# A change to a kernel

A Trainium2 kernel in raw Bass. Each change is traced through the code before it is run; then its result is given, and at the end why.

## The inputs

From the reference program:

~~~python
D_MODEL = 2048
BATCH = 1
SEQ = 512
DEPTH = 1
CHUNK = 64
D_CONV = 1024
CONV_WIDTH = 3
CONV_GROUPS = 16
D_SSM = 1024
SSM_GROUP = 16
N_SSM_GROUPS = D_SSM // SSM_GROUP
SSM_STATE = 64
DT_MIN = 1e-3
DT_MAX = 1e-1
N_EXPERTS = 16
N_EXPERT_GROUPS = 4
EXPERTS_PER_GROUP = N_EXPERTS // N_EXPERT_GROUPS
TOP_K = 2
D_FF = 1024
ROW_BLOCK = 128
LN_EPS = 1e-5
ALPHA = (2 * DEPTH) ** 0.25
BETA = (8 * DEPTH) ** -0.25
D_IN_PROJ = 3 * D_CONV + D_SSM + 2 * D_MODEL
kernel_name = "hybrid_conv_s5_moe_deepnorm"
~~~

The reference program's inputs, by name, type and shape:

~~~text
x: float32 [1, 512, 2048]
in_g: float32 [2048]
in_b: float32 [2048]
w_in: float32 [1, 2048, 8192]
conv_w: float32 [1, 3, 1024]
w_out_a: float32 [1, 1024, 2048]
ssm_a_re: float32 [1, 64, 64]
ssm_a_im: float32 [1, 64, 64]
ssm_log_dt: float32 [1, 64]
ssm_b_re: float32 [1, 64, 64, 16]
ssm_b_im: float32 [1, 64, 64, 16]
ssm_c_re: float32 [1, 64, 16, 64]
ssm_c_im: float32 [1, 64, 16, 64]
ssm_d: float32 [1, 1024]
w_glu: float32 [1, 1024, 4096]
w_o: float32 [1, 2048, 2048]
ln1_g: float32 [1, 2048]
ln1_b: float32 [1, 2048]
ln2_g: float32 [1, 2048]
ln2_b: float32 [1, 2048]
w_router: float32 [2048, 16]
b_router: float32 [16]
w_gate: float32 [1, 16, 2048, 1024]
w_up: float32 [1, 16, 2048, 1024]
w_down: float32 [1, 16, 1024, 2048]
~~~

## The kernel

This version passes the check below. Parts that the changes do not touch are left out, as marked.

~~~python
import math
import numpy as np
import concourse.bass as bass
from concourse import mybir
from contextlib import ExitStack
F32 = mybir.dt.float32
F32R = mybir.dt.float32r
I32 = mybir.dt.int32
BF16 = mybir.dt.bfloat16
ALU = mybir.AluOpType
ACT = mybir.ActivationFunctionType
AX = mybir.AxisListType
P = 128
T = 512
D = 2048
# ... lines 16 to 18 left out
G, H, N = 64, 16, 64
E, EG, EP = 16, 4, 4
F = 1024
EPS = 1e-5
ALPHA = 2.0 ** 0.25
TT = T // P
KD = D // P
# ... lines 26 to 29 left out
NCH = T // STEP
GG = G // 2
HG = GG // 2
N_U, N_CONV, N_OA, N_G, N_GLU, N_WO = 8, 24, 8, 32, 16, 16
# ... lines 34 to 38 left out
Q_WO = Q_GLU + N_GLU
Q_MOE = Q_WO + N_WO
PB = 24
NBLK = E + (2 * T - E) // P
# ... lines 43 to 45 left out
RM = 4
# ... lines 47 to 53 left out
class Link:
    def __init__(self, eng, sem):
        self.eng, self.sem, self.n = eng, sem, 0
    def go(self, ins):
        self.n += 1
        ins.then_inc(self.sem, 1)
    def wait(self):
        self.eng.wait_ge(self.sem, self.n)
    def link(self, ins):
        self.go(ins)
        self.wait()
# ... lines 65 to 68 left out
def tokens_by(pe, o, x_hi, x_lo, w_hi, w_lo, first, last):
    pe.matmul(o, lhsT=x_hi, rhs=w_hi, start=first, stop=False)
    pe.matmul(o, lhsT=x_lo, rhs=w_hi, start=False, stop=False)
    return pe.matmul(o, lhsT=x_hi, rhs=w_lo, start=False, stop=last)
def build_trunk(nc, x, in_g, in_b, w_in, conv_w, w_out_a, ssm_a_re, ssm_a_im, ssm_log_dt,
# ... lines 74 to 76 left out
    with ctx:
# ... lines 78 to 88 left out
        mx_hi = at("mx_hi", [P, KD, T], 64, F32R)
        mx_lo = at("mx_lo", [P, KD, T], 96, F32R)
# ... lines 91 to 109 left out
        W = at("W", [P, 2, HG, STEP + 1, H], 128)
# ... lines 111 to 129 left out
        x1 = at("x1", [P, TT, D], 128)
        lng1 = at("lng1", [P, D], 160)
        lnb1 = at("lnb1", [P, D], 168)
        x1T = at("x1T", [P, 2, KD, P], 176)
        lgT = at("lgT", [E, TT, P], 192)
        wr = at("wr", [P, KD, E], 196)
# ... lines 136 to 140 left out
        brb = at("brb", [P, E], 198)
        eio = at("eio", [P, 3, E], 198.125)
        gio = at("gio", [P, EG], 198.375)
        R = at("R", [P, 24, TT, E], 198.5)
# ... lines 145 to 147 left out
        xg_hi = at("xg_hi", [P, KD, P], 104, F32R)
        xg_lo = at("xg_lo", [P, KD, P], 112, F32R)
# ... lines 150 to 156 left out
        xr = at("xr", [P, TT, D], 0)
        lng2 = at("lng2", [P, D], 128)
        lnb2 = at("lnb2", [P, D], 136)
# ... lines 160 to 168 left out
        ident = small("ident", [P, P])
# ... lines 170 to 173 left out
        mv = small("mv", [P, TT, 2])
        rstd = small("rstd", [P, TT])
        nmr = small("nmr", [P, TT])
        tmp4 = small("tmp4", [P, TT])
        bst = small("bst", [P, TT, 4, 6])
        tab = small("tab", [P, 32], I32)
# ... lines 180 to 183 left out
        ahead = small("ahead", [P, 4])
        zeros = small("zeros", [P, NBLK + 1], I32)
        tokid = small("tokid", [P, TT], I32)
        assert base + place[0] * KB <= nc.sbuf_usable_end, (base + place[0] * KB, nc.sbuf_usable_end)
# ... lines 188 to 193 stand in the diff
        sg_d = nc.dram_tensor("sg_d", [2 * D, T], F32).ap()
        kp_d = nc.dram_tensor("kp_d", [GG, 2, H, 15 * H], F32).ap()
        y_d = nc.dram_tensor("y_d", [DS, STEP, NCH], F32).ap()
        x1_d = nc.dram_tensor("x1_d", [T, D], F32).ap()
        tok_d = nc.dram_tensor("tok_d", [(NBLK + 1) * P, 1], I32).ap()
        yb_d = nc.dram_tensor("yb_d", [NBLK * P, D], F32).ap()
        def sem(name):
            return ctx.enter_context(nc.semaphore(name))
# ... lines 202 to 205 left out
        s_used = sem("piece_used")
# ... lines 207 to 218 left out
        s_sq = sem("root_ready")
        s_rs = sem("row_scale_ready")
        s_xn = sem("rows_normalised")
        s_xm = sem("rows_scaled")
        s_rows = [sem(f"rows_ready{i}") for i in range(TT)]
# ... lines 224 to 238 left out
        s_bst = sem("ln1_statistics")
# ... lines 240 to 260 left out
        s_ysl = sem("ys_lo_ready")
        s_gin = sem("glu_inputs_loaded")
        s_sgt = sem("glu_gate_ready")
        s_gm = sem("mixed_ready")
# ... lines 265 to 270 stand in the diff
        s_x1c = sem("x1T_copied")
        s_log = sem("logits_done")
        s_lgt = sem("logits_copied")
        s_lgx = sem("logits_transposed")
        s_lgc = sem("logits_taken")
# ... lines 276 to 294 left out
        s_out = sem("output_stored")
# ... lines 296 to 300 left out
        def piece_rows(w, k0, nk, c0, nc_):
            return w[k0 * P:(k0 + nk) * P, bass.ds(c0, nc_)].rearrange("(k p) n -> p k n", p=P)
# ... lines 303 to 307 left out
        def _(sp):
            for t in range(TT):
                sp.dma_start(xin[:, t, :], x[0, t * P:(t + 1) * P, :]).then_inc(s_x[t], 16)
            def load(q, s, nk, src):
                sp.wait_ge(s_lo, q - RAW + 1)
                sp.dma_start(raw_v(s, nk), src).then_inc(s_raw[s], 16)
# ... lines 314 to 316 left out
            sp.dma_start(nat[:, 0, :], ssm_a_re[0].rearrange("(g r) n -> g (r n)", r=2)).then_inc(s_prm, 16)
            sp.dma_start(nat[:, 1, :], ssm_a_im[0].rearrange("(g r) n -> g (r n)", r=2)).then_inc(s_prm, 16)
            sp.dma_start(ldt[:], ssm_log_dt[0].rearrange("(g r) -> g r", r=2)).then_inc(s_ldt, 16)
            for c, b_ in enumerate((ssm_b_re, ssm_b_im)):
                sp.dma_start(braw[:, c, :, :], b_[0].rearrange("(g r) n h -> (r n) g h", r=2)).then_inc(s_prm, 16)
# ... lines 322 to 325 left out
            sp.dma_start(dnat[:], ssm_d[0].rearrange("(g q) -> g q", q=2 * H)).then_inc(s_prm, 16)
            sp.dma_start(cwn[:], conv_w[0].rearrange("w (a p) -> (w a) p", p=P)).then_inc(s_prm, 16)
            sp.wait_ge(s_const, 4)
            sp.dma_start(tok_d.rearrange("(p b) o -> p (b o)", p=P), zeros[:]).then_inc(s_zero, 16)
# ... lines 330 to 335 left out
            with sp.Fori(0, N_G // RAW) as r:
# ... lines 337 to 341 left out
            with sp.Fori(0, N_WO // RAW) as r:
                for i in range(RAW):
                    load(Q_WO + r * RAW + i, i, 4, piece_rows(w_o2, 4 * i, 4, r * 512, 512))
            def expert_piece(i, e):
# ... lines 346 to 351 left out
                if not isinstance(row, int):
                    row = sp.snap(row)
                return rows[bass.ds(row, 2 * P), c:c + 1024].rearrange("(k p) n -> p k n", p=P)
            def load_expert(q, i, e):
                s = i % RAWM
                if q is not None:
                    sp.wait_ge(s_lo, q - RAWM + 1)
                sp.dma_start(expert_raw(s).rearrange("p (k n) -> p k n", k=2), expert_piece(i % PB, e))\
                  .then_inc(s_rawm[s], 16)
            for i in range(RAW):
                load_expert(Q_MOE + i + RAWM - RAW, i, 0)
            sp.wait_ge(s_x1t, 4 * TT)
            sp.wait_ge(s_x1o, 16 * TT)
            for i in range(RAW, RAWM):
                load_expert(None, i, 0)
            def this_block(b, e):
                for i in range(RAWM, PB):
                    load_expert(Q_MOE + b * PB + i, i, e)
            def next_block(b, e):
                for i in range(PB, PB + RAWM):
                    load_expert(Q_MOE + b * PB + i, i, e)
            with sp.Fori(0, E - 1) as b:
                this_block(b, b)
                next_block(b, b + 1)
            sp.wait_ge(s_tab, 1)
            blocks = sp.value_load(tab[0:1, NBLK + 1:NBLK + 2], min_val=E, max_val=NBLK)
# ... lines 378 to 385 stand in the diff
                    sp.dma_start(xr[:, i, :], x1_d[i * P:(i + 1) * P, :]).then_inc(s_xr[i], 16)
# ... lines 387 to 392 stand in the diff
            lk.link(pool.memset(ident[:], 0.0))
            pool.affine_select(out=ident[:], in_=ident[:], compare_op=ALU.not_equal, fill=1.0, base=0,
                               pattern=[[-1, P]], channel_multiplier=1).then_inc(s_const, 1)
            pool.memset(zeros[:], 0).then_inc(s_const, 1)
            pool.memset(zrow[:], 0.0).then_inc(s_const, 1)
# ... lines 398 to 403 stand in the diff
                add_shift(xin, lnb, t, t + 1)
            pool.wait_ge(s_ldt, 16)
            pool.tensor_copy(nat[:, 2, :].rearrange("g (r n) -> g r n", r=2),
                             ldt[:].unsqueeze(2).to_broadcast([GG, 2, N])).then_inc(s_nat, 1)
            for t in range(TT):
                pool.wait_ge(s_rows[t], 1)
# ... lines 410 to 458 left out
            with pool.Fori(0, 8) as j:
                pool.wait_ge(s_gm, j + 2)
                for n, (src, row) in enumerate(((ya_d, j * UC), (sg_d, j * UC), (sg_d, j * UC + D))):
                    pool.dma_start(gin[:, n, :, :], src[bass.ds(row, UC), :]
                                   .rearrange("(c p) t -> p c t", p=P)).then_inc(s_gin, 16)
            pool.wait_ge(s_used, Q_WO)
            pool.wait_ge(s_x0o, 16 * TT)
            pool.dma_start(x1[:], x0_d.rearrange("(t p) d -> p t d", p=P)).then_inc(s_res, 16)
            pool.dma_start(lng1[:], ln1_g[0].partition_broadcast(P)).then_inc(s_lnp[1], 16)
            pool.dma_start(lnb1[:], ln1_b[0].partition_broadcast(P)).then_inc(s_lnp[1], 16)
            pool.dma_start(wr[:], w_router.rearrange("(k p) e -> p k e", p=P)).then_inc(s_lnp[1], 16)
            pool.dma_start(brb[:], b_router.partition_broadcast(P)).then_inc(s_lnp[1], 16)
            pool.wait_ge(s_gm, 10)
            pool.wait_ge(s_ml, 8)
            lk.link(pool.iota(RI[:, 0, 0:NOVER + 1], pattern=[[1, NOVER + 1]], base=0, channel_multiplier=0))
# ... lines 474 to 480 stand in the diff
                for k in range(2):
                    pool.indirect_dma_start(
                        out=tok_d[:, :], out_offset=bass.IndirectOffsetOnAxis(ap=dest[:, t, k:k + 1], axis=0),
# ... lines 484 to 486 left out
            def gather(b):
# ... lines 488 to 491 left out
                pool.indirect_dma_start(
                    out=xg[:], out_offset=None, in_=x1_d[:, :],
                    in_offset=bass.IndirectOffsetOnAxis(ap=bidx[:], axis=0)).then_inc(s_xg, 16)
# ... lines 495 to 498 left out
            blocks = pool.value_load(tab[0:1, NBLK + 1:NBLK + 2], min_val=E, max_val=NBLK)
            for b in range(E, NBLK):
                with pool.If(blocks > b):
                    gather(b + 1)
            pool.wait_ge(s_used, blocks * PB + Q_MOE)
            pool.wait_ge(s_x1o, blocks * 32 + 16 * TT)
# ... lines 505 to 507 left out
            for t in range(TT):
                for k in range(2):
                    pool.indirect_dma_start(
                        out=yg[:, t, k, :], out_offset=None, in_=yb_d[:, :],
# ... lines 512 to 520 stand in the diff
            act.dma_start(lnb[:], in_b.partition_broadcast(P)).then_inc(s_lnp[0], 16)
            def root(n):
                act.wait_ge(s_var, n + 1)
            def normalise(buf, t, n):
                act.wait_ge(s_rs, n)
                act.activation(buf[:, t, :], buf[:, t, :], ACT.Identity, bias=nmr[:, t:t + 1],
                               scale=rstd[:, t:t + 1]).then_inc(s_xn, 1)
            def rows_hi(t):
                for b in range(4):
                    act.wait_ge(s_tr, 4 * t + b + 1)
                    act.activation(xT_hi[:, 4 * b:4 * b + 4, t * P:(t + 1) * P],
                                   sets[t % 2][:, b, :].rearrange("p (k n) -> p k n", k=4), ACT.Copy)\
                       .then_inc(s_trh, 1)
                act.dma_start(x0_d[t * P:(t + 1) * P, :], xin[:, t, :]).then_inc(s_x0o, 16)
            def hi(q, s, whi_=whi, r=RD):
                act.wait_ge(s_raw[s], raw_count(q, s))
                if not isinstance(q, int) or q >= r:
                    act.wait_ge(s_used, q - r + 1)
                act.activation(whi_[:, s % r, :], raw[:, s, :], ACT.Copy).then_inc(s_hi, 1)
            def hi_expert(b, i):
                act.wait_ge(s_rawm[i % RAWM], b * (16 * PB // RAWM) + 16 * (i // RAWM + 1))
                act.wait_ge(s_used, b * PB + (Q_MOE + i - RM + 1))
                act.activation(mhi[:, i % RM, :], expert_raw(i % RAWM), ACT.Copy).then_inc(s_hi, 1)
# ... lines 544 to 546 left out
            act.activation(ahead[:, 2:3], ident[:, 0:1], ACT.Copy).then_inc(s_yb, 1)
            for t in range(TT):
                root(t)
                act.activation(tmp4[:, t:t + 1], rstd[:, t:t + 1], ACT.Sqrt).then_inc(s_sq, 1)
                normalise(xin, t, t + 1)
# ... lines 552 to 558 left out
            def leave(rows, view_out, view_in, func, buf, earlier, stored):
# ... lines 560 to 564 left out
                act.dma_start(rows, buf).then_inc(stored, 16)
            def after(m):
# ... lines 567 to 569 left out
                if m < Q_U:
                    i, part = divmod(n, 3)
                    if part == 0:
                        act.wait_ge(s_used, m + 1)
                        act.wait_ge(s_cm, i)
                        act.activation(cx[:], dn[:, 2 * (n % 2):2 * (n % 2) + 2, :], ACT.Copy).then_inc(s_cx, 1)
                    if part == 2:
# ... lines 577 to 579 left out
                        act.activation(pa_hi[:, 2 * i:2 * i + 2, :], ct[:], ACT.Copy).then_inc(s_pah, 1)
                elif m < Q_OA:
                    i = n - 12
                    act.wait_ge(s_used, m + 1)
# ... lines 584 to 588 left out
                elif m < Q_G:
                    j = m - Q_OA
                    act.wait_ge(s_used, m + 1)
# ... lines 592 to 594 left out
                else:
                    j = n - 24
                    act.wait_ge(s_used, m + 1)
# ... lines 598 to 600 left out
            def c_ready():
                act.wait_ge(s_ctr, 1)
                for c in range(2):
                    for a in range(2):
                        for r in range(2):
                            rows = slice(r * N, (r + 1) * N)
                            last = act.activation(
# ... lines 608 to 610 left out
                            last.then_inc(s_cc, 1)
            def v_ready(half, c):
# ... lines 613 to 616 left out
                for b in range(4):
                    act.activation(V[:, c, 4 * b:4 * b + 4, :], ex[:, b, :], ACT.Copy).then_inc(s_v, 1)
            def chunk_inputs(half):
                act.wait_ge(s_bu, half + 1)
                for c in range(2):
                    for b in range(2):
                        act.activation(S[:, c, 8 * b:8 * b + 8, :], ex[:, 2 * c + b, :], ACT.Copy).then_inc(s_s, 1)
# ... lines 624 to 630 left out
            for q in range(Q_GLU):
# ... lines 632 to 639 left out
                if q >= Q_G:
                    half, rel = divmod(q - Q_G, 16)
# ... lines 642 to 651 left out
            for k in range(8):
                act.activation(ys_hi[:, k, :].rearrange("p (n j) -> p j n", j=STEP),
                               yraw[:, k, :].rearrange("p (j n) -> p j n", j=STEP), ACT.Copy).then_inc(s_ysh, 1)
# ... lines 655 to 658 left out
            with act.Fori(0, 4) as r:
                for i in range(2):
# ... lines 661 to 664 left out
                    act.wait_ge(s_used, j * 2 + (Q_GLU + 2))
                    act.wait_ge(s_gm, j + 2)
                    act.activation(sgt[:], (dn, ex)[i][:, 2:4, :], ACT.Sigmoid).then_inc(s_sgt, 1)
                    act.wait_ge(s_gm, j + 3)
                    act.activation(mx_hi[:, bass.ds(2 * j, 2), :], gm[:], ACT.Copy).then_inc(s_mh, 1)
            with act.Fori(0, 3) as r:
                for i in range(4):
# ... lines 672 to 688 stand in the diff
                    act.wait_ge(s_x1t, 4 * t + n + 1)
# ... lines 690 to 699 stand in the diff
                act.wait_ge(s_xt, n * 2 + half + 1)
                for c in range(2):
                    k = 8 * half + 4 * c
                    act.activation(xg_hi[:, k:k + 4, :], banks[:, c, :].rearrange("p (k n) -> p k n", k=4),
                                   ACT.Copy).then_inc(s_xh, 1)
            def block_half_out(b, half):
                cols = slice(1024 * half, 1024 * (half + 1))
                act.activation(ybl[:, cols].rearrange("p (c n) -> p c n", c=2), ex[:, 2 * half:2 * half + 2, :],
                               ACT.Copy).then_inc(s_yb, 1)
                act.wait_ge(s_yb, b * 2 + 2 + half)
                act.dma_start(yb_d[bass.ds(b * P, P), cols], ybl[:, cols]).then_inc(s_x1o, 16)
            def this_block(b):
                for i in range(RM, PB):
                    hi_expert(b, i)
                    if i == 11:
                        act.wait_ge(s_used, b * PB + (Q_MOE + 8))
                        act.wait_ge(s_hm, b * 2 + 1)
                        for c in range(2):
                            act.activation(sil[:, c * 512:(c + 1) * 512], dn[:, c, :], ACT.Silu)\
                               .then_inc(s_sil, 1)
                    if i == 19:
                        for c in range(2):
                            act.wait_ge(s_ht, b * 2 + c + 1)
                            act.activation(h_hi[:, 4 * c:4 * c + 4, :],
                                           dn[:, 2 + c, :].rearrange("p (k n) -> p k n", k=4), ACT.Copy)\
# ... lines 725 to 728 left out
                act.wait_ge(s_used, b * PB + (Q_MOE + 20))
                act.wait_ge(s_x1o, b * 32 + 16 * TT)
                block_half_out(b, 0)
            def next_block(b):
                for i in range(PB, PB + RM):
                    hi_expert(b, i)
            def block_out(b):
                act.wait_ge(s_used, b * PB + (Q_MOE + 24))
                block_half_out(b, 1)
            block_rows_hi(0, 0)
            block_rows_hi(0, 1, ex)
            with act.Fori(0, E - 1) as b:
                this_block(b)
                next_block(b)
                block_out(b)
            act.wait_ge(s_tab, 1)
            blocks = act.value_load(tab[0:1, NBLK + 1:NBLK + 2], min_val=E, max_val=NBLK)
# ... lines 746 to 766 stand in the diff
            link = lk.link
            tt, ts, stt = dve.tensor_tensor, dve.tensor_scalar, dve.scalar_tensor_tensor
            def lo(q, s, whi_=whi, wlo_=wlo, r=RD):
                dve.wait_ge(s_hi, q + 1)
                tt(wlo_[:, s % r, :], raw[:, s, :], whi_[:, s % r, :].bitcast(F32), ALU.subtract).then_inc(s_lo, 1)
            def lo_expert(b, i):
                dve.wait_ge(s_hi, b * PB + (Q_MOE + i + 1))
                tt(mlo[:, i % RM, :], expert_raw(i % RAWM), mhi[:, i % RM, :].bitcast(F32), ALU.subtract)\
                    .then_inc(s_lo, 1)
            def stats(buf, t):
                for c in range(4):
                    lk.go(dve.bn_stats(bst[:, t, c, :], buf[:, t, c * 512:(c + 1) * 512]))
                lk.wait()
                link(dve.bn_aggr(mv[:, t, :], bst[:, t, :, :]))
            def row_scale(sl, n):
                ts(rstd[:, sl], mv[:, sl, 1], EPS, None, ALU.add).then_inc(s_var, 1)
                dve.wait_ge(s_sq, n)
                link(dve.reciprocal(nmr[:, sl], tmp4[:, sl]))
                link(tt(tmp4[:, sl], rstd[:, sl], nmr[:, sl], ALU.mult))
                link(tt(tmp4[:, sl], tmp4[:, sl], nmr[:, sl], ALU.mult))
                link(ts(tmp4[:, sl], tmp4[:, sl], -0.5, 1.5, ALU.mult, ALU.add))
                link(tt(rstd[:, sl], nmr[:, sl], tmp4[:, sl], ALU.mult))
                stt(nmr[:, sl], mv[:, sl, 0], -1.0, rstd[:, sl], ALU.mult, ALU.mult).then_inc(s_rs, 1)
            def scale_rows(buf, gain, t, n):
                dve.wait_ge(s_xn, n)
                tt(buf[:, t, :], buf[:, t, :], gain[:], ALU.mult).then_inc(s_xm, 1)
            def shift_rows(buf, shift, t, n):
                dve.wait_ge(s_xm, n)
                tt(buf[:, t, :], buf[:, t, :], shift[:], ALU.add).then_inc(s_rows[t], 1)
            def rows_lo(t):
                for b in range(4):
                    dve.wait_ge(s_trh, 4 * t + b + 1)
                    tt(xT_lo[:, 4 * b:4 * b + 4, t * P:(t + 1) * P],
                       sets[t % 2][:, b, :].rearrange("p (k n) -> p k n", k=4),
# ... lines 801 to 844 left out
            def parameters_1():
# ... lines 846 to 848 left out
                dve.tensor_copy(dgv[:], ex[0:2 * H, 0, 3 * GG:4 * GG]).then_inc(s_pcp, 1)
                dve.tensor_copy(cw[:], ex[:, 0, 4 * GG:4 * GG + 24].rearrange("p (w a) -> p a w", w=3)).then_inc(s_pcp, 1)
# ... lines 851 to 906 left out
            def times_a(dst, src, half, op, done=None):
# ... lines 908 to 912 left out
                lk.wait()
# ... lines 914 to 924 left out
            def w_steps(half, steps, done=None):
                for d in steps:
                    if d == 0:
# ... lines 928 to 930 left out
                        lk.wait()
                    else:
                        times_a(W[:, :, :, d, :], W[:, :, :, d - 1, :], half, ALU.subtract, done)
            def block_diagonal(half):
# ... lines 935 to 938 left out
                lk.wait()
# ... lines 940 to 942 left out
            def advance(half, power, dst, src, nb, done=None):
# ... lines 944 to 951 left out
                lk.wait()
# ... lines 953 to 966 left out
            def pad_k(half):
# ... lines 968 to 972 left out
                lk.wait()
                tt(kpd[:, :, 7, :], kpd[:, :, 7, :], dsk[:, half * HG:(half + 1) * HG, :], ALU.add)\
                    .then_inc(s_kp, 1)
            def conv_after(m):
# ... lines 977 to 979 left out
                if part == 1:
                    dve.wait_ge(s_cx, i + 1)
                    dve.wait_ge(s_used, m + 1)
                    tt(cv[:, :, 2:], b2, cx[:], ALU.mult).then_inc(s_cm, 1)
                    dve.wait_ge(s_cm, i + 1)
                    for k in range(CONV_WIDTH):
# ... lines 986 to 990 left out
                        lk.wait()
                if part == 2:
                    dve.wait_ge(s_used, m + 1)
# ... lines 994 to 998 left out
            for q in range(Q_GLU):
# ... lines 1000 to 1014 left out
                if q >= Q_G:
                    half, rel = divmod(q - Q_G, 16)
                    if rel == 1:
# ... lines 1018 to 1020 left out
                        else:
                            dve.wait_ge(s_used, Q_G)
# ... lines 1023 to 1058 left out
            with dve.Fori(0, 4) as r:
                for i in range(2):
# ... lines 1061 to 1067 left out
                    tt(gm[:], (dn, ex)[i][:, 0:2, :], sgt[:], ALU.mult).then_inc(s_link, 1)
# ... lines 1069 to 1074 left out
                    tt(mx_lo[:, bass.ds(2 * j, 2), :], gm[:], mx_hi[:, bass.ds(2 * j, 2), :].bitcast(F32),
# ... lines 1076 to 1078 left out
            def residual(c, banks):
                for t in range(TT):
                    stt(x1[:, t, bass.ds(c * 512, 512)], x1[:, t, bass.ds(c * 512, 512)], ALPHA,
                        banks[:, t, :], ALU.mult, ALU.add).then_inc(s_wof, 1)
                dve.wait_ge(s_wof, c * 4 + 4)
                for t in range(TT):
                    dve.bn_stats(bst[:, t, bass.ds(c, 1), :].rearrange("p o s -> p (o s)"),
                                 x1[:, t, bass.ds(c * 512, 512)]).then_inc(s_bst, 1)
            def wo_chunk(c, banks):
                dve.wait_ge(s_used, Q_WO + 4 * c + 4)
                residual(c, banks)
            dve.wait_ge(s_res, 16)
            for c in range(3):
                for i in range(4):
                    lo(Q_WO + 4 * c + i + 2, (i + 2) % RAW)
# ... lines 1094 to 1112 stand in the diff
                return R[:, i, :, :].rearrange("p t (g e) -> p t g e", e=EP)
            def rs(i):
                return R[:, i, :, 0:EG]
            def over_e(ap):
                return ap.unsqueeze(3).to_broadcast([P, TT, EG, EP])
            def over_16(ap):
                return ap.unsqueeze(2).to_broadcast([P, TT, E])
# ... lines 1120 to 1126 stand in the diff
            link(tt(rv(0), rv(0), over_16(one), ALU.subtract))
            exp_of(rv(2), rv(0), rv(3), rv(4), rv(5), rv(6))
            link(dve.tensor_reduce(one, rv(2), AX.X, ALU.add))
            link(dve.reciprocal(one, one))
# ... lines 1131 to 1139 left out
            link(stt(rv(10), rv(8), -2.0, rv(2), ALU.mult, ALU.add))
# ... lines 1141 to 1147 left out
            lk.go(tt(rg(16), rg(8), over_e(rs(15)), ALU.mult))
            lk.go(tt(rg(17), rg(12), over_e(rs(15)), ALU.mult))
            lk.wait()
# ... lines 1151 to 1156 left out
            for k, i in enumerate((7, 11)):
                link(dve.tensor_reduce(R[:, 19, :, 0], rs(i), AX.X, ALU.add))
                link(tt(wts[:, :, k], R[:, 19, :, 0], one, ALU.mult))
            dve.wait_ge(s_rnk, 1)
            link(dve.tensor_copy(R[:, 20, :, :], dn[:, 3, 0:TT * E].rearrange("p (t e) -> p t e", t=TT)))
            cnt, ov, inc, kk = R[:, 21, 0, :], R[:, 21, 1, :], R[:, 21, 2, :], R[:, 21, 3, :]
            link(dve.tensor_copy(cnt, dn[:, 3, TT * E:(TT + 1) * E]))
            link(ts(ov, cnt, float(P), None, ALU.is_gt))
            for m in (2, 3):
                link(stt(ov, cnt, float(m * P), ov, ALU.is_gt, ALU.add))
            link(dve.tensor_tensor_scan(inc, ones[:], ov, 0.0, ALU.mult, ALU.add))
            link(tt(kk, inc, ov, ALU.subtract))
# ... lines 1169 to 1177 left out
            dve.tensor_copy(dest[:], R[:, 19, :, 0:2]).then_inc(s_dst, 1)
            link(tt(ovk[:], inc.unsqueeze(1).to_broadcast([P, NOVER + 1, E]),
                    ovn[:].unsqueeze(2).to_broadcast([P, NOVER + 1, E]), ALU.is_le))
            link(dve.tensor_reduce(R[:, 23, 0, 0:NOVER + 1], ovk[:], AX.X, ALU.add))
            link(ts(R[:, 23, 0, 0:NOVER + 1], R[:, 23, 0, 0:NOVER + 1], float(E - 1), None, ALU.min))
            lk.go(dve.tensor_copy(tab[:, 0:E], eio[:, 0, :]))
            lk.go(dve.tensor_copy(tab[:, E:NBLK + 1], R[:, 23, 0, 0:NOVER + 1]))
            lk.wait()
            ts(tab[:, NBLK + 1:NBLK + 2], inc[:, E - 1:E], float(E), None, ALU.add).then_inc(s_tab, 1)
            def block_rows_lo(n, half, banks=dn):
                for c in range(2):
                    dve.wait_ge(s_xh, n * 4 + 2 * half + c + 1)
                    k = 8 * half + 4 * c
                    tt(xg_lo[:, k:k + 4, :], banks[:, c, :].rearrange("p (k n) -> p k n", k=4),
                       xg_hi[:, k:k + 4, :].bitcast(F32), ALU.subtract).then_inc(s_xl, 1)
            def this_block(b):
                for i in range(RM, PB):
                    lo_expert(b, i)
                    if i == 18:
                        dve.wait_ge(s_used, b * PB + (Q_MOE + 16))
                        for c in range(2):
                            dve.wait_ge(s_sil, b * 2 + c + 1)
                            tt(hid[:, c * 512:(c + 1) * 512], sil[:, c * 512:(c + 1) * 512], dn[:, 2 + c, :],
                               ALU.mult).then_inc(s_hm, 1)
                    if i == 19:
                        for c in range(2):
                            dve.wait_ge(s_hh, b * 2 + c + 1)
                            tt(h_lo[:, 4 * c:4 * c + 4, :], dn[:, 2 + c, :].rearrange("p (k n) -> p k n", k=4),
# ... lines 1206 to 1209 left out
            def next_block(b):
                for i in range(PB, PB + RM):
                    lo_expert(b, i)
            block_rows_lo(0, 0)
            block_rows_lo(0, 1, ex)
            with dve.Fori(0, E - 1) as b:
                this_block(b)
                next_block(b)
            blocks = dve.value_load(tab[0:1, NBLK + 1:NBLK + 2], min_val=E, max_val=NBLK)
# ... lines 1219 to 1236 stand in the diff
            for t in range(TT):
                pe.wait_ge(s_rows[t], 1)
                for b in range(4):
                    if t >= 2:
                        pe.wait_ge(s_trl, 4 * (t - 2) + b + 1)
                    for k in range(4):
                        mm = pe.transpose(sets[t % 2][:, b, k * P:(k + 1) * P],
                                          xin[:, t, (4 * b + k) * P:(4 * b + k + 1) * P], ident[:])
                    mm.then_inc(s_tr, 1)
            def three(o, w, wl, r_, rl, first, last):
                pe.matmul(o, lhsT=w, rhs=r_, start=first, stop=False)
                pe.matmul(o, lhsT=w, rhs=rl, start=False, stop=False)
                return pe.matmul(o, lhsT=wl, rhs=r_, start=False, stop=last)
            def unit_piece(q, s, par, rhs, k0, first, last, banks=dn):
# ... lines 1251 to 1254 left out
                for k in range(8):
                    for c in range(2):
                        cs = slice(c * P, (c + 1) * P)
                        mm = three(banks[:, 2 * par + c, :], h[:, k, cs], l[:, k, cs],
                                   hi_[:, k0 + k, :], lo_[:, k0 + k, :], first and k == 0, last and k == 7)
                mm.then_inc(s_used, 1)
# ... lines 1261 to 1270 left out
            def parameter_transposes():
# ... lines 1272 to 1274 left out
                for i in range(3):
                    pe.transpose(ex[:, 0, i * GG:(i + 1) * GG], nat[:, i, :], ident[0:GG, 0:GG])
                pe.transpose(ex[0:2 * H, 0, 3 * GG:4 * GG], dnat[:], ident[0:GG, 0:GG])
                mm = pe.transpose(ex[:, 0, 4 * GG:4 * GG + 24], cwn[:], ident[0:24, 0:24])
                mm.then_inc(s_ptr, 1)
            def c_transposes():
                pe.wait_ge(s_pcp, 3)
                for c in range(2):
                    for a in range(8):
                        mm = pe.transpose(ex[:, 2 * c + a // 4, (a % 4) * P:(a % 4 + 1) * P],
                                          cnat[:, c, a, :, :].rearrange("p o n -> p (o n)"), ident[:])
                mm.then_inc(s_ctr, 1)
            def vt_transposes(half, c):
# ... lines 1288 to 1295 left out
                for g in range(HG):
                    mm = pe.transpose(ex[:, g // 4, (g % 4) * P:(g % 4 + 1) * P],
                                      VT[:, c, g, :, :].rearrange("p i h -> p (i h)"), ident[:])
                mm.then_inc(s_vtr, 1)
            def chunk_inputs(half):
                pe.wait_ge(s_u, 16 * 8 * (half + 1))
                pe.wait_ge(s_v, 8 * (half + 1))
                for c in range(2):
                    for g in range(HG):
                        for r in range(2):
                            slot = c * HG + g
                            mm = pe.matmul(ex[r * N:(r + 1) * N, slot // 8, (slot % 8) * NCH:(slot % 8 + 1) * NCH],
                                           lhsT=V[:, c, g, r * N:(r + 1) * N], rhs=U[:, 2 * g + r, :],
                                           start=True, stop=True)
                mm.then_inc(s_bu, 1)
            def kernels(half):
                pe.wait_ge(s_w, half + 1)
                pe.wait_ge(s_s, 4 * (half + 1))
                for g in range(HG):
                    for c in range(2):
                        mm = pe.matmul(ex[0:2 * H, g // 4, (g % 4) * P:(g % 4 + 1) * P],
# ... lines 1317 to 1319 left out
                mm.then_inc(s_k, 1)
            def outputs(half):
# ... lines 1322 to 1324 left out
                for g in range(HG):
                    for r in range(2):
# ... lines 1327 to 1329 left out
                        for c in range(2):
                            mm = pe.matmul(o[:, 1:], lhsT=W[rows, c, g, 1:, :].rearrange("p d h -> p (d h)"),
                                           rhs=S[rows, c, g, 0:NCH - 1], start=False, stop=(c == 1))
                mm.then_inc(s_y, 1)
            pe.wait_ge(s_trl, 16)
            for q in range(Q_GLU):
# ... lines 1336 to 1349 left out
                if q >= Q_G:
                    half, rel = divmod(q - Q_G, 16)
# ... lines 1352 to 1363 left out
            with pe.Fori(0, 4) as r:
                for i in range(2):
# ... lines 1366 to 1370 left out
                    unit_piece(q, (2 * i) % RAW, 0, (ys_hi, ys_lo), 0, True, True, (dn, ex)[i])
                    unit_piece(q + 1, (2 * i + 1) % RAW, 1, (ys_hi, ys_lo), 0, True, True, (dn, ex)[i])
            pe.wait_ge(s_ml, 7)
            for c in range(4):
                banks = (dn, ex)[c % 2]
                if c == 1:
                    pe.wait_ge(s_gm, 10)
                if c >= 2:
                    pe.wait_ge(s_wof, 4 * (c - 1))
                for i in range(4):
                    q = Q_WO + 4 * c + i
                    h = whi[:, q % RD, :].rearrange("p (k n) -> p k n", k=4)
                    l = wlo[:, q % RD, :].rearrange("p (k n) -> p k n", k=4)
# ... lines 1384 to 1409 stand in the diff
                            logits_transpose(t - 2)
                        if t >= 1:
                            router(t - 1)
# ... lines 1413 to 1419 stand in the diff
            router(TT - 1)
            logits_transpose(TT - 1)
            pe.wait_ge(s_const2, 2)
            pe.wait_ge(s_msk, 1)
            for t in range(TT + 1):
                o = dn[:, 3, t * E:(t + 1) * E]
                for t_ in range(t):
                    mm = pe.matmul(o, lhsT=onesb[:], rhs=mask[:, t_, :], start=(t_ == 0), stop=(t_ == t - 1 and t == TT))
                if t < TT:
                    mm = pe.matmul(o, lhsT=tri[:], rhs=mask[:, t, :], start=(t == 0), stop=True)
            mm.then_inc(s_rnk, 1)
            def rows_transpose(n, half, banks=dn):
                if half == 0:
                    pe.wait_ge(s_xg, n * 16 + 16)
                elif banks is dn:
                    pe.wait_ge(s_xl, n * 4 + 2)
                for k in range(8):
                    mm = pe.transpose(banks[:, k // 4, (k % 4) * P:(k % 4 + 1) * P],
                                      xg[:, (8 * half + k) * P:(8 * half + k + 1) * P], ident[:])
                mm.then_inc(s_xt, 1)
            def expert_matmuls(q, s, banks, xh, xl, k0, first, last):
                h = mhi[:, s % RM, :].rearrange("p (k n) -> p k n", k=2)
                l = mlo[:, s % RM, :].rearrange("p (k n) -> p k n", k=2)
                pe.wait_ge(s_lo, q + 1)
                for k in range(2):
                    for c in range(2):
                        cs = slice(c * 512, (c + 1) * 512)
                        mm = tokens_by(pe, banks[c], xh[:, k0 + k, :], xl[:, k0 + k, :], h[:, k, cs], l[:, k, cs],
                                       first and k == 0, last and k == 1)
                mm.then_inc(s_used, 1)
            def expert_piece(b, i):
                q = Q_MOE + b * PB + i
                i = i % PB
                if i < 16:
                    banks = [dn[:, 2 * (i // 8) + c, :] for c in range(2)]
                    expert_matmuls(q, i % RM, banks, xg_hi, xg_lo, 2 * (i % 8), i % 8 == 0, i % 8 == 7)
                else:
                    banks = [ex[:, 2 * ((i - 16) // 4) + c, :] for c in range(2)]
                    expert_matmuls(q, i % RM, banks, h_hi, h_lo, 2 * (i % 4), i % 4 == 0, i % 4 == 3)
            def this_block(b):
# ... lines 1460 to 1463 left out
                for c in range(2):
                    pe.wait_ge(s_hm, b * 2 + c + 2)
                    for k in range(4):
                        mm = pe.transpose(dn[:, 2 + c, k * P:(k + 1) * P],
                                          hid[:, (4 * c + k) * P:(4 * c + k + 1) * P], ident[:])
                    mm.then_inc(s_ht, 1)
# ... lines 1470 to 1476 left out
            def next_block(b):
                pe.wait_ge(s_xl, b * 4 + 8)
                for i in range(PB, PB + 3):
                    expert_piece(b, i)
            pe.wait_ge(s_dst, 1)
            rows_transpose(0, 0)
            rows_transpose(0, 1, ex)
# ... lines 1484 to 1487 left out
            with pe.Fori(0, E - 1) as b:
                this_block(b)
                next_block(b)
            pe.wait_ge(s_tab, 1)
            blocks = pe.value_load(tab[0:1, NBLK + 1:NBLK + 2], min_val=E, max_val=NBLK)
# ... lines 1493 to 1500 stand in the diff
def kernel(**inputs):
    import numpy as _np
    import concourse.bacc as _bacc
# ... lines 1504 to 1515 left out
~~~

## The check

Each version is built for the chip and then run in the instruction-level simulator with its race detector on. The run must end, and the outputs must be finite and agree with the reference within bounds. A version can fail by a data race, a semaphore race, a deadlock, NaN or inf, wrong values, a read of memory that it has not written, or a refusal by the build. The simulator fills memory that was never written with NaN and refuses most reads of bytes that still belong to an earlier tile.

## Change 1, to the kernel above

~~~diff
--- before.py
+++ after.py
@@ -188,6 +188,7 @@
         dn = ctx.enter_context(nc.psum_tensor("dn", [P, 4, 512], F32))
         ex = ctx.enter_context(nc.psum_tensor("ex", [P, 4, 512], F32))
         sets = (ex, dn)
+        sets1 = (dn, ex)
         x0_d = nc.dram_tensor("x0_d", [T, D], F32).ap()
         u_d = nc.dram_tensor("u_d", [DS, STEP, NCH], F32).ap()
         ya_d = nc.dram_tensor("ya_d", [D, T], F32).ap()
@@ -265,6 +266,7 @@
         s_mh = sem("mixed_hi")
         s_ml = sem("mixed_lo")
         s_wof = sem("w_o_banks_free")
+        s_wt = sem("w_o_tile_done")
         s_res = sem("residual_loaded")
         s_x1o = sem("x1_then_blocks_stored")
         s_x1t = sem("x1_transposed")
@@ -378,8 +380,8 @@
             with sp.Fori(E - 1, NBLK) as b:
                 with sp.If(b < blocks):
                     this_block(b, sp.value_load(tab[0:1, bass.ds(b, 1)], min_val=0, max_val=E - 1))
-                with sp.If(b < blocks - 1):
-                    next_block(b, sp.value_load(tab[0:1, bass.ds(b + 1, 1)], min_val=0, max_val=E - 1))
+                    with sp.If(b < blocks - 1):
+                        next_block(b, sp.value_load(tab[0:1, bass.ds(b + 1, 1)], min_val=0, max_val=E - 1))
             for i in range(TT + 2):
                 sp.wait_ge(s_lo, blocks * PB + (Q_MOE - RAWM + i + 1))
                 if i < TT:
@@ -387,6 +389,10 @@
                 else:
                     sp.dma_start((lng2, lnb2)[i - TT][:], (ln2_g, ln2_b)[i - TT][0].partition_broadcast(P))\
                       .then_inc(s_lnp[2], 16)
+            for t in range(TT):
+                sp.wait_ge(s_rows[t], 3)
+                sp.dma_start(out[0, t * P:(t + 1) * P, :], xr[:, t, :]).then_inc(s_out, 16)
+            sp.wait_ge(s_out, 16 * TT)
         @block.gpsimd
         def _(pool):
             lk = Link(pool, s_plink)
@@ -398,6 +404,10 @@
             pool.iota(tokid[:], pattern=[[P, TT]], base=0, channel_multiplier=1).then_inc(s_const, 1)
             def add_shift(buf, shift, t, n):
                 pool.wait_ge(s_xm, n)
+                pool.tensor_tensor(buf[:, t, :], buf[:, t, :], shift[:], ALU.add).then_inc(s_rows[t], 1)
+            def scale_shift(buf, gain, shift, t, n):
+                pool.wait_ge(s_xn, n)
+                lk.link(pool.tensor_tensor(buf[:, t, :], buf[:, t, :], gain[:], ALU.mult))
                 pool.tensor_tensor(buf[:, t, :], buf[:, t, :], shift[:], ALU.add).then_inc(s_rows[t], 1)
             pool.wait_ge(s_lnp[0], 32)
             for t in range(2):
@@ -474,7 +484,7 @@
             pool.tensor_copy(ovn[:], RI[:, 0, 0:NOVER + 1]).then_inc(s_const2, 1)
             pool.wait_ge(s_lnp[1], 64)
             for t in (1, 3):
-                add_shift(x1, lnb1, t, TT + t + 1)
+                scale_shift(x1, lng1, lnb1, t, TT + t + 1)
             pool.wait_ge(s_zero, 16)
             pool.wait_ge(s_dst, 1)
             for t in range(TT):
@@ -512,9 +522,7 @@
                         in_offset=bass.IndirectOffsetOnAxis(ap=back[:, t, k:k + 1], axis=0)).then_inc(s_yr[t], 16)
             pool.wait_ge(s_lnp[2], 32)
             for t in range(3):
-                pool.wait_ge(s_xn, 2 * TT + t + 1)
-                lk.link(pool.tensor_tensor(xr[:, t, :], xr[:, t, :], lng2[:], ALU.mult))
-                pool.tensor_tensor(xr[:, t, :], xr[:, t, :], lnb2[:], ALU.add).then_inc(s_rows[t], 1)
+                scale_shift(xr, lng2, lnb2, t, 2 * TT + t + 1)
         @block.scalar
         def _(act):
             act.dma_start(lng[:], in_g.partition_broadcast(P)).then_inc(s_lnp[0], 16)
@@ -672,17 +680,10 @@
                     hi(Q_WO + 4 * r + i + 2, (i + 2) % RAW)
             hi(Q_WO + 14, 2)
             hi(Q_WO + 15, 3)
-            act.wait_ge(s_used, Q_MOE)
-            for i in range(RM):
-                hi_expert(0, i)
-            root(TT)
-            act.activation(tmp4[:], rstd[:], ACT.Sqrt).then_inc(s_sq, 1)
-            for t in range(TT):
-                normalise(x1, t, TT + 1)
             def logits_out(t):
                 act.wait_ge(s_log, t + 1)
-                act.activation(lgT[:, t, :], sets[t % 2][0:E, 0, 0:P], ACT.Copy).then_inc(s_lgt, 1)
-            for t in range(TT):
+                act.activation(lgT[:, t, :], sets1[t % 2][0:E, 0, 0:P], ACT.Copy).then_inc(s_lgt, 1)
+            def x1_out(t):
                 act.wait_ge(s_rows[t], 2)
                 act.dma_start(x1_d[t * P:(t + 1) * P, :], x1[:, t, :]).then_inc(s_x1o, 16)
                 for n, b in enumerate((1, 2, 3, 0)):
@@ -690,10 +691,27 @@
                     if t >= 2 and n == 0:
                         act.wait_ge(s_log, t - 1)
                     act.activation(x1T[:, t % 2, 4 * b:4 * b + 4, :],
-                                   sets[t % 2][:, b, :].rearrange("p (k n) -> p k n", k=4), ACT.Copy)\
+                                   sets1[t % 2][:, b, :].rearrange("p (k n) -> p k n", k=4), ACT.Copy)\
                        .then_inc(s_x1c, 1)
                     if t >= 2 and n == 0:
                         logits_out(t - 2)
+            def ln1(t):
+                root(TT + t)
+                act.activation(tmp4[:, t:t + 1], rstd[:, t:t + 1], ACT.Sqrt).then_inc(s_sq, 1)
+                normalise(x1, t, TT + t + 1)
+            ln1(0)
+            ln1(1)
+            x1_out(0)
+            ln1(2)
+            ln1(3)
+            x1_out(1)
+            act.wait_ge(s_used, Q_MOE)
+            hi_expert(0, 0)
+            hi_expert(0, 1)
+            x1_out(2)
+            hi_expert(0, 2)
+            hi_expert(0, 3)
+            x1_out(3)
             logits_out(TT - 2)
             logits_out(TT - 1)
             def block_rows_hi(n, half, banks=dn):
@@ -746,21 +764,16 @@
             with act.Fori(E - 1, NBLK) as b:
                 with act.If(b < blocks):
                     this_block(b)
-                with act.If(b < blocks - 1):
-                    next_block(b)
-                with act.If(b < blocks):
+                    with act.If(b < blocks - 1):
+                        next_block(b)
                     block_out(b)
             for t in range(TT):
                 act.wait_ge(s_xr[t], 16)
                 act.activation(xr[:, t, :], xr[:, t, :], ACT.Copy, scale=ALPHA).then_inc(s_xa, 1)
             for t in range(TT):
-                root(TT + 1 + t)
+                root(2 * TT + t)
                 act.activation(tmp4[:, t:t + 1], rstd[:, t:t + 1], ACT.Sqrt).then_inc(s_sq, 1)
-                normalise(xr, t, TT + 2 + t)
-            for t in range(TT):
-                act.wait_ge(s_rows[t], 3)
-                act.dma_start(out[0, t * P:(t + 1) * P, :], xr[:, t, :]).then_inc(s_out, 16)
-            act.wait_ge(s_out, 16 * TT)
+                normalise(xr, t, 2 * TT + t + 1)
         @block.vector
         def _(dve):
             lk = Link(dve, s_link)
@@ -1094,19 +1107,29 @@
                 wo_chunk(c, (dn, ex)[c % 2])
             lo(Q_WO + 14, 2)
             lo(Q_WO + 15, 3)
-            wo_chunk(3, ex)
-            dve.wait_ge(s_bst, 16)
-            for t in range(TT):
-                lk.go(dve.bn_aggr(mv[:, t, :], bst[:, t, :, :]))
-            lk.wait()
-            row_scale(slice(0, TT), TT + 1)
+            def last_chunk(t):
+                if t < TT - 1:
+                    dve.wait_ge(s_wt, t + 1)
+                else:
+                    dve.wait_ge(s_used, Q_MOE)
+                stt(x1[:, t, 3 * 512:], x1[:, t, 3 * 512:], ALPHA, ex[:, t, :], ALU.mult, ALU.add).then_inc(s_wof, 1)
+                dve.wait_ge(s_wof, 12 + t + 1)
+                link(dve.bn_stats(bst[:, t, 3, :], x1[:, t, 3 * 512:]))
+                link(dve.bn_aggr(mv[:, t, :], bst[:, t, :, :]))
+                row_scale(slice(t, t + 1), TT + t + 1)
+            def finish(t, n):
+                scale_rows(x1, lng1, t, TT + t + 1)
+                shift_rows(x1, lnb1, t, n)
+            dve.wait_ge(s_bst, 12)
+            last_chunk(0)
+            last_chunk(1)
             dve.wait_ge(s_lnp[1], 64)
-            for t in range(TT):
-                scale_rows(x1, lng1, t, TT + t + 1)
-                if t % 2 == 0:
-                    shift_rows(x1, lnb1, t, TT + t + 1)
-            for i in range(RM):
-                lo_expert(0, i)
+            finish(0, TT + 1)
+            last_chunk(2)
+            last_chunk(3)
+            finish(2, TT + 2)
+            lo_expert(0, 0)
+            lo_expert(0, 1)
             def rv(i):
                 return R[:, i, :, :]
             def rg(i):
@@ -1120,7 +1143,10 @@
             dve.wait_ge(s_const2, 2)
             for t in range(TT):
                 dve.wait_ge(s_lgx, t + 1)
-                tt(R[:, 0, t, :], sets[t % 2][:, 0, P:P + E], brb[:], ALU.add).then_inc(s_lgc, 1)
+                tt(R[:, 0, t, :], sets1[t % 2][:, 0, P:P + E], brb[:], ALU.add).then_inc(s_lgc, 1)
+                if t == 0:
+                    lo_expert(0, 2)
+                    lo_expert(0, 3)
             dve.wait_ge(s_lgc, TT)
             one = R[:, 1, :, 0]
             link(dve.tensor_reduce(one, rv(0), AX.X, ALU.max))
@@ -1219,18 +1245,18 @@
             with dve.Fori(E - 1, NBLK) as b:
                 with dve.If(b < blocks):
                     this_block(b)
-                with dve.If(b < blocks - 1):
-                    next_block(b)
+                    with dve.If(b < blocks - 1):
+                        next_block(b)
             for t in range(TT):
                 dve.wait_ge(s_xa, t + 1)
                 dve.wait_ge(s_yr[t], 32)
                 link(stt(xr[:, t, :], yg[:, t, 0, :], wts[:, t, 0:1], xr[:, t, :], ALU.mult, ALU.add))
                 link(stt(xr[:, t, :], yg[:, t, 1, :], wts[:, t, 1:2], xr[:, t, :], ALU.mult, ALU.add))
                 stats(xr, t)
-                row_scale(slice(t, t + 1), TT + 2 + t)
+                row_scale(slice(t, t + 1), 2 * TT + t + 1)
             dve.wait_ge(s_lnp[2], 32)
             scale_rows(xr, lng2, TT - 1, 3 * TT)
-            shift_rows(xr, lnb2, TT - 1, 2 * TT + 1)
+            shift_rows(xr, lnb2, TT - 1, TT + 3)
         @block.tensor
         def _(pe):
             pe.wait_ge(s_const, 4)
@@ -1384,26 +1410,29 @@
                     pe.wait_ge(s_lo, q + 1)
                     if c == 0 and i == 3:
                         pe.wait_ge(s_ml, 8)
-                    for k in range(4):
-                        kk = 4 * i + k
-                        for t in range(TT):
-                            ts_ = slice(t * P, (t + 1) * P)
-                            mm = tokens_by(pe, banks[:, t, :], mx_hi[:, kk, ts_], mx_lo[:, kk, ts_],
-                                           h[:, k, :], l[:, k, :], kk == 0, kk == KD - 1)
+                    last = c == 3 and i == 3
+                    for n in range(4 * TT):
+                        (t, k) = divmod(n, 4) if last else divmod(n, TT)[::-1]
+                        kk, ts_ = 4 * i + k, slice(t * P, (t + 1) * P)
+                        mm = tokens_by(pe, banks[:, t, :], mx_hi[:, kk, ts_], mx_lo[:, kk, ts_],
+                                       h[:, k, :], l[:, k, :], kk == 0, kk == KD - 1)
+                        if last and k == 3 and t < TT - 1:
+                            mm.then_inc(s_wt, 1)
                     mm.then_inc(s_used, 1)
             def router(t):
                 pe.wait_ge(s_x1c, 4 * t + 4)
                 for k in range(KD):
-                    mm = pe.matmul(sets[t % 2][0:E, 0, 0:P], lhsT=wr[:, k, :], rhs=x1T[:, t % 2, k, :],
+                    mm = pe.matmul(sets1[t % 2][0:E, 0, 0:P], lhsT=wr[:, k, :], rhs=x1T[:, t % 2, k, :],
                                    start=(k == 0), stop=(k == KD - 1))
                 mm.then_inc(s_log, 1)
             def logits_transpose(t):
                 pe.wait_ge(s_lgt, t + 1)
-                pe.transpose(sets[t % 2][:, 0, P:P + E], lgT[:, t, :], ident[0:E, 0:E]).then_inc(s_lgx, 1)
-            pe.wait_ge(s_wof, 16)
+                pe.transpose(sets1[t % 2][:, 0, P:P + E], lgT[:, t, :], ident[0:E, 0:E]).then_inc(s_lgx, 1)
             pe.wait_ge(s_lnp[1], 64)
             for t in range(TT):
                 pe.wait_ge(s_rows[t], 2)
+                if t < 2:
+                    pe.wait_ge(s_wof, (12, 16)[t])
                 for b in (1, 2, 3, 0):
                     if b == 0:
                         if t >= 2:
@@ -1413,7 +1442,7 @@
                         if t >= 2:
                             pe.wait_ge(s_lgc, t - 1)
                     for k in range(4):
-                        mm = pe.transpose(sets[t % 2][:, b, k * P:(k + 1) * P],
+                        mm = pe.transpose(sets1[t % 2][:, b, k * P:(k + 1) * P],
                                           x1[:, t, (4 * b + k) * P:(4 * b + k + 1) * P], ident[:])
                     mm.then_inc(s_x1t, 1)
             logits_transpose(TT - 2)
@@ -1493,8 +1522,8 @@
             with pe.Fori(E - 1, NBLK) as b:
                 with pe.If(b < blocks):
                     this_block(b)
-                with pe.If(b < blocks - 1):
-                    next_block(b)
+                    with pe.If(b < blocks - 1):
+                        next_block(b)
 _INS = ["x", "in_g", "in_b", "w_in", "conv_w", "w_out_a", "ssm_a_re", "ssm_a_im", "ssm_log_dt",
         "ssm_b_re", "ssm_b_im", "ssm_c_re", "ssm_c_im", "ssm_d", "w_glu", "w_o",
         "ln1_g", "ln1_b", "ln2_g", "ln2_b", "w_router", "b_router", "w_gate", "w_up", "w_down"]
~~~

### Trace

1. Hunks in order.
 - `sets1 = (dn, ex)` and the new semaphore `s_wt` are added.
 - SP: `next_block` is nested in the first If, and the four `out` stores and the `s_out` wait arrive.
 - Pool: `scale_shift` (gain on Pool) for x1 tiles 1 and 3, and for xr.
 - ACT: x1 statistics per tile, `x1_out`, `hi_expert(0, 0..3)` spread between tiles, reads from `sets1`, nested Ifs, LN2 indices from 2*TT, `out` stores removed.
 - DVE: `last_chunk`, `finish`, `lo_expert` split, `sets1`, nested If, final counts.
 - PE: the last W_O piece runs tile by tile with `s_wt`, x1 transposes go to `sets1`, `s_wof` waits move, nested If.

2. Last W_O piece. Does the new loop visit the same pairs? Not last: n=0 gives divmod(0,4)=(0,0); n=5 gives (1,1); n=6 gives (1,2), reversed to t=2, k=1; n=15 gives t=3, k=3. That is the old order, k outer. Last: n=0..3 is t=0 with k=0..3, and n=15 is t=3, k=3. There kk=12..15, so `kk == 0` never starts a group and kk=15 stops one. `s_wt` rises at n=3, 7 and 11 to 3. `s_used` rises at n=15 to Q_MOE. The two increments never share a matmul. The TensorE page says matmuls complete in program order, so `s_wt` >= t+1 covers tile t's whole sum.

3. Does DVE collide with PE in ex? Tile t sits in ex bank t. DVE reads bank 0 after `s_wt` 1, while PE writes bank 1 onwards. Tile 3 is read after `s_used` Q_MOE. Banks stay distinct.

4. Statistics. Chunks 0 to 2 give `s_wof` 12 and `s_bst` 12, matching `wait_ge(s_bst, 12)`. In `last_chunk(t)` the stt raises `s_wof` to 13+t, the wait `12 + t + 1` agrees, then linked bn_stats and bn_aggr follow. All four slots of `bst[:, t]` are written and waited before the aggregation.

5. Row-scale counts. LN0 leaves `s_var`, `s_sq`, `s_rs`, `s_xn` at 4. For x1, t=0: `row_scale(…, 5)` makes `s_var` 5; `root(4)` waits 5; the sqrt makes `s_sq` 5; `s_rs` 5; `normalise(x1, 0, 5)`; `s_xn` 5. At t=3 each is 8. LN2 t=0: `root(8)` waits 9, row_scale n=9, normalise n=9. At t=3 all are 12. Columns `t:t+1` of `tmp4`, `rstd`, `nmr` keep tiles apart.

6. `s_xm` now loses Pool's tiles. LN0 leaves 4. `finish(0, 5)` raises to 5, `finish(2, 6)` to 6, and the final xr scale to 7, against `shift_rows(..., TT + 3)`, 7. Pool's `scale_shift` no longer waits on `s_xm`: it waits `s_xn` 6 for t=1 and 8 for t=3, links the multiply, then adds. LN2 waits 9, 10, 11, and DVE's `scale_rows(…, 3 * TT)` waits 12. SBUF float32 operands only, so Pool is legal, and the link satisfies the GPSIMD page's warning on consecutive instructions. `lng1` is covered by `s_lnp[1]` 64.

7. First bank use by the transposes. Tile 0 goes to dn, last read by chunk 2's residual: `s_wof` 12 closes it. Tile 1 goes to ex: `s_wof` 16 requires DVE's read of tile 3. Both waits come before any transpose of that tile.

8. Can the order across engines deadlock? ACT runs ln1(0), ln1(1), x1_out(0). The latter needs `s_rows[0]` 2, from `finish(0)`, which DVE reaches after last_chunk(1), whose `s_sq` 6 comes from ln1(1), earlier. PE transposes tile 0 with `s_wof` 12 only, so ACT gets `s_x1t` 1..4. Then ln1(2) and ln1(3) meet last_chunk(2) and (3). `s_wof` 16 is raised before the last `s_sq` wait. PE tile 1 needs `s_rows[1]` 2 from Pool, whose `s_xn` 6 is there. Its bank 0 step runs router(0), waiting `s_x1c` 4 from x1_out(0). ACT's x1_out(1) then completes.

9. Middle trip, tile 2. ACT does hi_expert 0 and 1 (their `s_used` needs are below Q_MOE), which frees DVE's lo_expert 0 and 1. x1_out(2) takes bank 1, having waited `s_log` 1, then logits_out(0). PE's logits_transpose(0) waits `s_lgt` 1, router(1) waits `s_x1c` 8, then `s_lgc` 1. DVE raises `s_lgc` to 1 before it stops at lo_expert(0, 2), which waits for ACT's hi_expert(0, 2), issued after x1_out(2). Had the lo pieces stood before that addition, a cycle would exist; the addition precedes `if t == 0:`. Tile 3: hi_expert 2 and 3 precede x1_out(3), so DVE reaches t=1 and gives `s_lgc` 2. The loop drains.

10. Are the expert raws available without a later event? SP's early loads wait `s_lo` >= Q_MOE+i-RAW+1, at most Q_MOE for i=RAW-1. The definition of RAW is left out, but the `(i + 2) % RAW` use with four pieces a chunk fits 4, so pieces 0 to 3 need no later `s_lo`.

11. PSUM conflicts with the swapped sets. Router(0) writes dn bank 0 after ACT's copy (`s_x1c` 4). Tile 2's first transposes use dn banks 1 to 3 while ACT reads the logits in bank 0. Transposing into bank 0 waits `s_lgc` 1. Router(2) follows `s_x1c` 12. At the end router(3) writes ex bank 0, after `s_x1c` 16, and `s_lgc` 2 freed tile 1's logits there; DVE may read tile 2 in dn bank 0 meanwhile. The ranks use dn bank 3 after `s_msk`, and `rows_transpose` waits `s_dst`. Nothing overlaps in one bank.

12. ACT no longer waits Q_MOE before writing `x1T` (176 to 192 KB). Could PE still be reading older operands? Its first write waits `s_x1t` 1, which PE completes after every W_O matmul. `mhi`'s address is left out; its writes still follow `wait_ge(s_used, Q_MOE)`, and `mlo` follows `s_hi`. Reuse of `x1T[:, 0]` waits `s_log` 1.

13. Nested Ifs. blocks-1 > b implies blocks > b, so the same instructions run for b=15 and for the last block, and ACT keeps this, next, out. `tab` is read under the same condition. Whether register values cross a nested If is the builder's matter.

14. Output stores on SP. Each waits `s_rows[t]` 3: LN0, LN1 and LN2 give one each. SP has already issued the xr and LN2 loads that these need, so no cycle. `s_out` 64 is waited on SP itself. No wait on `s_out` is left on ACT.

15. Weighing. Every changed count agrees, and no cycle or shared bank appears. The riskiest new access is tile 1's transposes into ex right after the last W_O piece, closed by `pe.wait_ge(s_wof, (12, 16)[t])`; next is DVE's read of ex bank t under `s_wt`. Left-out addresses and nested If support remain the small doubts. The forecast is a pass.

Verdict before the run: it passes the check (chance of passing: 88 in 100).

### Result

The version passed the check.

## Why change 1 passed

A near version deadlocked:

~~~text
DeadlockException: Deadlock detected!
simulate(): machine quiescent with 45 timeline(s) still parked — deadlock:
  core 0 I-1121: parked on SemWait { wait: SyncWait { sync_type: semaphore, id: 197, ant_name: Some("destinations_ready"), wait_mode: sem_ge_imm, wait_value: Some(1), wait_reg: None }, receive_overhead_ns: 8 }
  core 0 I-2168: parked on SemWait { wait: SyncWait { sync_type: semaphore, id: 189, ant_name: Some("x1_transposed"), wait_mode: sem_ge_imm, wait_value: Some(12), wait_reg: None }, receive_overhead_ns: 8 }
[cut]
~~~

From that version to this one:

~~~diff
--- before.py
+++ after.py
@@ -1129,6 +1129,6 @@
             last_chunk(3)
             finish(2, TT + 2)
-            for i in range(RM):
-                lo_expert(0, i)
+            lo_expert(0, 0)
+            lo_expert(0, 1)
             def rv(i):
                 return R[:, i, :, :]
@@ -1145,4 +1145,7 @@
                 dve.wait_ge(s_lgx, t + 1)
                 tt(R[:, 0, t, :], sets1[t % 2][:, 0, P:P + E], brb[:], ALU.add).then_inc(s_lgc, 1)
+                if t == 0:
+                    lo_expert(0, 2)
+                    lo_expert(0, 3)
             dve.wait_ge(s_lgc, TT)
             one = R[:, 1, :, 0]
~~~

The tightest point is the order of DVE work against ACT's expert pieces. ACT issues `hi_expert(0, 2)` only after `x1_out(2)`. That copy's last part, bank 0, waits for `s_x1t` at 4*2+3+1 = 12. PE transposes bank 0 of tile 2 only after `pe.wait_ge(s_lgc, t - 1)`, which is 1, and DVE raises `s_lgc` to 1 with the first logits addition.

In this version only `lo_expert(0, 0)` and `lo_expert(0, 1)` stand before that addition. Their high parts precede `x1_out(2)`. `lo_expert(0, 2)` and `lo_expert(0, 3)` follow the addition under `if t == 0:`, so the chain drains.

The near version ran all RM pieces first. DVE then waits in `lo_expert(0, 2)` for `s_hi` at Q_MOE + 3, ACT waits in `x1_out(2)`, PE waits for `s_lgc` 1, and DVE cannot supply it. The message shows `x1_transposed` parked at 12, exactly ACT's wait. The parked `destinations_ready` at 1 is a downstream wait, since DVE never reaches the copy to `dest`; its engine is likely Pool. The PE and DVE waits are not in the printed part of the message. The deciding rule comes from the code: each engine runs its own stream in order, and no wait may depend on an instruction behind another wait of its own cycle.

The trace in hindsight. The forecast was right. Step 9 decided it: it followed tile 2 through `s_lgc` 1, and stated that the low pieces placed before the addition would close a cycle, which the near version's message confirms. Recounted, the parked value is 12 and the missing `s_lgc` value is 1.



Step 10 inferred RAW as 4 from use because its definition is left out; the printed W_O load loop supports it. Steps 12 and 13 left open an unprinted address and the nested If. The passing run settles both for the checker. It settles nothing about the chip, where this version was not run.

To carry over. When a change interleaves two chains of work across in-order engines, take each wait placed ahead of an increment and check that its producer does not itself stand behind a wait for that increment. Here this means the first logits addition against the expert pieces split around `x1_out(2)`.
